# A change to a kernel

A Trainium2 kernel in raw Bass. Each change is traced through the code before it is run; then its result is given, and at the end why.

## The inputs

From the reference program:

~~~python
D_MODEL = 1024
BATCH = 1
SEQ = 1024
DEPTH = 1
PLE_DIM = 256
GDN_HEADS = 4
GDN_HEAD_DIM = 128
GDN_WIDTH = GDN_HEADS * GDN_HEAD_DIM
GDN_CONV = 4
GDN_CHUNK = 64
SB_HEADS = 8
SB_HEAD_DIM = 64
SB_WIDTH = SB_HEADS * SB_HEAD_DIM
SB_BLOCK = 128
D_MIX = GDN_WIDTH + SB_WIDTH
IN_COLS = 4 * GDN_WIDTH + 2 * GDN_HEADS + 3 * SB_WIDTH
N_GROUPS = 8
EXPERTS_PER_GROUP = 8
N_EXPERTS = N_GROUPS * EXPERTS_PER_GROUP
TOP_K = 2
D_EXPERT = D_MODEL // 4
MOE_BLOCK = 128
EPS = 1e-6
kernel_name = 'hybrid_gdn_stickbreak_hmoe_block'
_drawn_inputs = setup_inputs
def setup_inputs(seed: int = 0) -> dict:
    key = jax.random.key(seed)
    ks = jax.random.split(key, 22)
    f32 = jnp.float32
    def normal(k, shape, scale):
        return jax.random.normal(k, shape, f32) * scale
    def gain(k, shape):
        return 1.0 + 0.02 * jax.random.normal(k, shape, f32)
    return {
        'x': normal(ks[0], (BATCH, SEQ, D_MODEL), 1.0),
        'p': normal(ks[1], (DEPTH, BATCH, SEQ, PLE_DIM), 1.0),
        'ln_mix': gain(ks[2], (DEPTH, D_MODEL)),
        'w_in': normal(ks[3], (DEPTH, D_MODEL, IN_COLS), D_MODEL ** -0.5),
        'conv_w': normal(ks[4], (DEPTH, GDN_CONV, 3 * GDN_WIDTH), GDN_CONV ** -0.5),
        'a_log': jnp.log(jax.random.uniform(ks[5], (DEPTH, GDN_HEADS), f32, 1.0, 16.0)),
        'dt_bias': normal(ks[6], (DEPTH, GDN_HEADS), 0.1),
        'gdn_norm_w': gain(ks[7], (DEPTH, GDN_HEAD_DIM)),
        'sb_norm_w': gain(ks[8], (DEPTH, SB_HEAD_DIM)),
        'w_out': normal(ks[9], (DEPTH, D_MIX, D_MODEL), D_MIX ** -0.5),
        'ln_moe': gain(ks[10], (DEPTH, D_MODEL)),
        'w_router_group': normal(ks[11], (DEPTH, D_MODEL, N_GROUPS), D_MODEL ** -0.5),
        'b_router_group': normal(ks[12], (DEPTH, N_GROUPS), 0.01),
        'w_router_expert': normal(ks[13], (DEPTH, D_MODEL, N_EXPERTS), D_MODEL ** -0.5),
        'b_router_expert': normal(ks[14], (DEPTH, N_EXPERTS), 0.01),
        'w_expert_gate': normal(ks[15], (DEPTH, N_EXPERTS, D_MODEL, D_EXPERT), D_MODEL ** -0.5),
        'w_expert_up': normal(ks[16], (DEPTH, N_EXPERTS, D_MODEL, D_EXPERT), D_MODEL ** -0.5),
        'w_expert_down': normal(ks[17], (DEPTH, N_EXPERTS, D_EXPERT, D_MODEL), D_EXPERT ** -0.5),
        'ln_ple': gain(ks[18], (DEPTH, D_MODEL)),
        'w_ple_gate': normal(ks[19], (DEPTH, D_MODEL, D_MODEL), D_MODEL ** -0.5),
        'w_ple_proj': normal(ks[20], (DEPTH, PLE_DIM, D_MODEL), PLE_DIM ** -0.5),
        'ln_final': gain(ks[21], (D_MODEL,)),
    }
def setup_inputs(seed=0):
    import zlib
    import numpy as np
    out = dict(_drawn_inputs(seed))
    spreads = {}
    factors = {'a_log': 5.089,
     'dt_bias': 8.0,
     'gdn_norm_w': 5.471,
     'sb_norm_w': 3.176,
     'ln_moe': 3.077,
     'b_router_group': 6.598,
     'b_router_expert': 6.183,
     'ln_ple': 8.0,
     'ln_final': 2.748}
    for name, (base, spread) in spreads.items():
        noise = np.random.default_rng([zlib.crc32(name.encode()), seed]).standard_normal(out[name].shape)
        drawn = base * np.exp(spread * noise) if base else spread * noise
        out[name] = jnp.asarray(drawn.astype(out[name].dtype))
    for name, factor in factors.items():
        out[name] = (out[name] * factor).astype(out[name].dtype)
    return out
~~~

## The kernel

This version passes the check below. Parts that the changes do not touch are left out, as marked.

~~~python
import numpy as np
import concourse.bass as bass
from concourse import mybir
from contextlib import ExitStack
F32 = mybir.dt.float32
BF16 = mybir.dt.bfloat16
I32 = mybir.dt.int32
U32 = mybir.dt.uint32
ALU = mybir.AluOpType
ACT = mybir.ActivationFunctionType
AX = mybir.AxisListType
ds = bass.ds
P = 128
SEQ, D = 1024, 1024
NT = SEQ // P
KT = D // P
GH, GD, CONV = 4, 128, 4
GW = GH * GD
SH, SD = 8, 64
# ... lines 20 to 29 left out
NG, EPG, NE, DE, PLE = 8, 8, 64, 256, 256
EPS = 1e-6
BS = 32
NBLK = P // BS
def shape_constants():
    i = np.arange(P)
    row, col = i[:, None], i[None, :]
# ... lines 37 to 44 left out
def stage_front(nc, A, S):
# ... lines 46 to 52 left out
    ident, v_sb, mx = S["ident"], S["v_sb"], S["mx"]
# ... lines 54 to 59 left out
    with ExitStack() as ctx:
        sb = lambda n, s, d=F32: ctx.enter_context(nc.sbuf_tensor(n, s, d))
        pb = lambda n, s, d=F32: ctx.enter_context(nc.psum_tensor(n, s, d))
        sems = []
        def sem(n):
            sems.append(nc.alloc_semaphore(n))
            return sems[-1]
# ... lines 67 to 95 left out
        z_sb = mx[:, 0:NT // 2, :].rearrange("p a (b n) -> p (a b) n", b=2)
# ... lines 97 to 112 left out
        const_in, nh_done, ss_done, ms_done, rs_done, xn_done, tr_done, hT_done, taps_tr, taps_ok = (sem(n) for n in (
# ... lines 114 to 129 left out
        with nc.Block() as block:
            @block.sync
            def _(sp):
# ... lines 133 to 212 left out
            def _(pe):
# ... lines 214 to 292 left out
            def _(act):
# ... lines 294 to 357 left out
            def _(dve):
# ... lines 359 to 435 left out
                for c in range(NT):
                    s = c % 2
                    hs = slice(c * GH, (c + 1) * GH)
                    row = lambda n: row_b[:, s, n, :].rearrange("p (h i) -> p h i", h=GH)
# ... lines 440 to 469 left out
            def _(pool):
                pool.memset(neghalf[:], -0.5).then_inc(nh_done, 1)
                pool.wait_ge(nh_done, 1)
                for t in range(NT):
                    pool.wait_ge(ss_done, t + 1)
                    pool.tensor_scalar(rsx[:, t:t + 1], ssx[:, t:t + 1], 1.0 / D, EPS, ALU.mult, ALU.add).then_inc(ms_done, 1)
                    pool.wait_ge(ms_done, t + 1)
                    pool.tensor_tensor(rsx[:, t:t + 1], rsx[:, t:t + 1], neghalf[:], ALU.pow).then_inc(rs_done, 1)
# ... lines 478 to 487 left out
STRIPS = [[(t, n, c0, min(c0 + 512, (t + 1) * P), e) for n, t in enumerate(ts) for c0 in ((512, 0) if t >= 4 else (0,)) for e in range(2)]
          for ts in ROUNDS]
NS = len(STRIPS[0])
def stage_mixers(nc, A, S):
    ident, masks, dmask = S["ident"], S["masks"], S["dmask"]
    decay_qk, decay_kk = S["decay_qk"], S["decay_kk"]
    beta, col_kd, col_last, coef, col_q = S["beta"], S["col_kd"], S["col_last"], S["coef"], S["col_q"]
    w_o, nw, w_r, b_r, ln_row, z_sb = S["wide"], S["nw"], S["w_r"], S["b_r"], S["ln_row"], S["z_sb"]
    z_in, wo_in, nw_in, wo_ok, small_in = S["z_in"], S["wo_in"], S["nw_in"], S["wo_ok"], S["small_in"]
    v_sb, mx, x_diag = S["v_sb"], S["mx"], S["x_diag"]
# ... lines 498 to 502 left out
    assert len(STRIPS[1]) == NS and SH == NT and 2 * SD == P
    G = NT * NS
    at = lambda g: STRIPS[g // NS % 2][g % NS]
    with ExitStack() as ctx:
        sb = lambda n, s, d=F32: ctx.enter_context(nc.sbuf_tensor(n, s, d))
        pb = lambda n, s, d=F32: ctx.enter_context(nc.psum_tensor(n, s, d))
        sem = lambda n: ctx.enter_context(nc.semaphore(n))
# ... lines 510 to 524 stand in the diff
        OB = pb("OB", [P, 4, P])
        setup, own_ok = sem("m_setup"), sem("own_ok")
        qk_done, vt_done, kt_done, xt_done, XT_ok = (sem(n) for n in ("qk_done", "vt_done", "kt_done", "xt_done", "XT_ok"))
        y_done, z_done, ks_done, qs_done, vn_done, o_done, ds_done = (sem(n) for n in ("y_done", "z_done", "ks_done", "qs_done", "vn_done", "o_done", "ds_done"))
# ... lines 529 to 541 stand in the diff
            if n > 0:
                e.wait_ge(s, n)
        with nc.Block() as block:
            @block.sync
            def _(sp):
                def load_z(t):
                    sp.dma_start(z_sb[:, t % 2], z_v[:, t, :]).then_inc(z_in[t % 2], 16)
                load_z(0)
                load_z(1)
                sp.dma_start(nw[:, 0:1], A["gdn_norm_w"][0].rearrange("(p a) -> p a", a=1)).then_inc(nw_in, 16)
# ... lines 552 to 562 stand in the diff
                    if i % 2 and i // 2 + 2 < NT // 2:
                        sp.wait_ge(log_done, (i + 1) * NS)
# ... lines 565 to 570 stand in the diff
                    t, n, c0, c1, e = at(g)
                    i = g // NS
                    g2 = i // 2
                    if g % (2 * NS) == 0:
                        pe.wait_ge(head_in[g2 % 2], 16 * (g2 // 2 + 1))
                    if e == 0:
                        reach(pe, sig_done, g)
                    d = slice(e * SD, (e + 1) * SD)
                    pe.matmul(LB[e][:, 0:c1 - c0], qk_st[d, g2 % 2, 0, t * P:(t + 1) * P], qk_st[d, g2 % 2, 1, c0:c1],
                              start=True, stop=True).then_inc(log_done, 1)
                def transposes(g):
                    t, n, c0, c1, e = at(g)
                    pe.wait_ge(w_done, g + 1)
                    reach(pe, ev_done, g - 1)
# ... lines 585 to 600 stand in the diff
                    q, k, v = gst[:, s, 0:GH], gst[:, s, GH:2 * GH], gst[:, s, 2 * GH:3 * GH]
                    if piece == "xq":
                        pe.wait_ge(chunk_in[s], 16 * (i // 2 + 1))
                        reach(pe, O_ok, i)
                        for h in range(GH):
                            last = pe.transpose(GC[:, h, :], X[:, h, :], ident[:])
# ... lines 607 to 633 left out
                    elif piece[0] == "z":
                        n = int(piece[1])
# ... lines 636 to 639 left out
                        for h in range(GH):
                            if n == 1:
                                last = pe.matmul(GB[:, h, :], XT[:, h, :], Y[:, h, :], start=True, stop=True)
                            else:
# ... lines 644 to 649 stand in the diff
                        pe.wait_ge(kd_ok, i + 1)
                        for h in range(GH):
                            last = pe.matmul(GB[:, h, :], q[:, h, :], St[:, h, :], start=True, stop=True)
                        last.then_inc(qs_done, 1)
                    elif piece == "vn":
# ... lines 655 to 659 left out
                    elif piece == "ods":
                        pe.wait_ge(VN_ok, i + 1)
                        for h in range(GH):
                            last = pe.matmul(GA[:, h, :], kd[:, h, :], VN[:, h, :], start=True, stop=True)
                        last.then_inc(ds_done, 1)
# ... lines 665 to 671 stand in the diff
                        logits(g + 1)
                    if g < G:
                        for p in named(PE_AT, 2 * (g % NS)):
# ... lines 675 to 682 stand in the diff
            @block.scalar
            def _(act):
                flat = lambda x: x[:].rearrange("p h n -> p (h n)")
                def breaks(g):
                    t, n, c0, c1, e = at(g)
                    m = c1 - c0
                    act.wait_ge(log_done, g + 1)
                    reach(act, w_done, g - 1)
                    act.activation(rem[:, e, 0:m], LB[e][:, 0:m], ACT.Sigmoid, scale=-SD ** -0.5)
                    act.activation(brk[:, e, 0:m], LB[e][:, 0:m], ACT.Sigmoid, scale=SD ** -0.5).then_inc(sig_done, 1)
                def evacuate(g):
# ... lines 694 to 712 stand in the diff
                        act.activation(flat(Y), flat(GA), ACT.Copy).then_inc(Y_ok, 1)
                    if piece in ("xq", "y2"):
                        act.wait_ge(xt_done, i * LV + (1 if piece == "xq" else 2))
                        act.activation(flat(XT), flat(GC), ACT.Copy).then_inc(XT_ok, 1)
# ... lines 717 to 723 stand in the diff
                for g in range(G + 2):
                    if g < G:
                        breaks(g)
                        for p in named(ACT_AT, 2 * (g % NS)):
                            delta(p, g // NS)
                    if g >= NS and g % NS == 3:
                        attended(g // NS - 1)
# ... lines 731 to 737 left out
            def _(dve):
                dve.memset(St[:], 0.0).then_inc(setup, 1)
                for n in range(2):
                    dve.memset(Pm[:, n, SEQ:SEQ + 1], 0.0).then_inc(setup, 1)
                dve.wait_ge(setup, 3)
                dve.wait_ge(own_ok, 2)
                dve.wait_ge(mask_in, 16)
                def scan(g):
                    t, n, c0, c1, e = at(g)
                    m = c1 - c0
                    o = SEQ - (t + 1) * P
                    first = c1 == (t + 1) * P
                    dve.wait_ge(sig_done, g + 1)
                    if first:
                        reach(dve, w_done, g - 1)
                    else:
                        dve.wait_ge(scan_done, g - 1)
# ... lines 755 to 773 stand in the diff
                        reach(dve, S_ok, i)
                        dve.tensor_tensor(Sg[:], St[:], b3(col_last[:, hs]), ALU.mult).then_inc(Sg_ok, 1)
                    elif piece in ("x", "xT"):
                        n = 1 if piece == "x" else 2
                        dve.wait_ge(z_done, i * LV + n)
                        dve.wait_ge(XT_ok, i * LV + n)
                        to, of = (X, GB) if n == 1 else (XT, GC)
                        dve.copy_predicated(to[:], masks[:, n - 1, :].unsqueeze(1).to_broadcast([P, GH, P]), of[:]).then_inc(X_ok, 1)
                    elif piece == "v":
# ... lines 783 to 787 left out
                    elif piece == "r":
# ... lines 789 to 793 left out
                        dve.tensor_tensor(mx[:, i, 0:GW].rearrange("p (h n) -> p h n", h=GH), GB[:], b3(col_q[:, hs]), ALU.mult).then_inc(o_step, 1)
                    elif piece == "s":
                        dve.wait_ge(ds_done, i + 1)
                        dve.wait_ge(Sg_ok, i + 1)
                        dve.tensor_tensor(St[:], Sg[:], GA[:], ALU.add).then_inc(S_ok, 1)
                    elif piece == "o":
                        dve.wait_ge(o_done, i + 1)
                        dve.wait_ge(o_step, i + 1)
# ... lines 802 to 816 stand in the diff
                        delta(p, g // NS)
            @block.gpsimd
            def _(pool):
                def weights(g):
                    t, n, c0, c1, e = at(g)
                    m = c1 - c0
                    o = SEQ - (t + 1) * P
                    pool.wait_ge(scan_done, g + 1)
                    reach(pool, tr_done, g - 2)
                    pool.tensor_tensor(wt[:, g % 3, 0:m], brk[:, e, 0:m], Pm[:, e, o + c0 + 1:o + c1 + 1], ALU.mult).then_inc(w_done, 1)
                def begin(i):
# ... lines 828 to 830 left out
                    pool.tensor_tensor(blk(X[:]), x_diag[:, i * GH:(i + 1) * GH, :].unsqueeze(2).to_broadcast([P, GH, NBLK, BS]),
                                       blk(dmask[:].unsqueeze(1).to_broadcast([P, GH, P])), ALU.mult).then_inc(init_ok, 1)
                pool.wait_ge(dmask_in, 16)
                begin(0)
                pool.memset(own[:, 0:512 - P], 0.0).then_inc(own_ok, 1)
                pool.tensor_copy(own[:, 512 - P:], ident[:]).then_inc(own_ok, 1)
                pool.memset(nhalf[:], -0.5)
                for g in range(G):
# ... lines 839 to 841 left out
                    if k == 5 and i > 0:
                        pool.wait_ge(nss_ok, i)
                        pool.tensor_scalar(nss[:], nss[:], 1.0 / GD, EPS, ALU.mult, ALU.add).then_inc(nms_ok, 1)
                        pool.wait_ge(nms_ok, i)
                        pool.tensor_tensor(nss[:], nss[:], nhalf[:], ALU.pow).then_inc(nrs_ok, 1)
# ... lines 847 to 862 left out
def stage_output_projection(nc, A, S):
    ident, mx, lg_sb = (S[n] for n in ("ident", "mx", "lg_sb"))
    w_o, w_r, b_r, ln_row, z_sb = S["wide"], S["w_r"], S["b_r"], S["ln_row"], S["z_sb"]
    z_in, wo_ok, small_in = S["z_in"], S["wo_ok"], S["small_in"]
    NR = NG + NE
    HK = KT // 2
    x_v = A["x"][0].rearrange("(t p) d -> p t d", p=P)
    h_v = S["h_d"].rearrange("(t p) d -> p t d", p=P)
    with ExitStack() as ctx:
        sb = lambda n, s, d=F32: ctx.enter_context(nc.sbuf_tensor(n, s, d))
        pb = lambda n, s, d=F32: ctx.enter_context(nc.psum_tensor(n, s, d))
        sem = lambda n: ctx.enter_context(nc.semaphore(n))
        onehot, rank, npass, tab = S["onehot"], S["rank"], S["npass"], S["tab"]
        val, at_slot, slot_id, choice = S["val"], S["at_slot"], S["slot_id"], S["choice"]
        h_sb, x_sb = S["xg"], S["p_all"].rearrange("p t c -> p (t c)").rearrange("p (s d) -> p s d", s=2)
# ... lines 878 to 883 stand in the diff
        hT = sb("hT4", [P, KT, P])
        p_m = pb("p_m", [P, KT, P])
# ... lines 886 to 888 left out
        ps_rank = pb("ps_rank", [P, NT, NE])
        ps_cnt, p_tab = p_h[:, 0, 0:NE], p_m[:, HK, :]
        ps_of = lambda t: ps_rank[:, t, :] if t < NT - 1 else p_h[:, HK, 0:NE]
        i8, i64, steps = sb("i8", [P, NG]), sb("i64", [P, NE]), sb("r_steps", [P, SEQ // CAP])
        before, ones = sb("before", [P, P], BF16), sb("r_ones", [P, P], BF16)
# ... lines 894 to 897 left out
        empty, tabf = sb("r_empty", [P, 2 * NE]), sb("r_tabf", [P, 2, NE])
# ... lines 899 to 904 left out
        pT = z_sb[:, 0].rearrange("p (t k n) -> p t k n", t=EARLY, k=PT)
# ... lines 906 to 921 stand in the diff
                def load_rows(t, s):
# ... lines 923 to 929 left out
                def store_h(t, s):
                    sp.wait_ge(h_ok, t + 1)
                    sp.dma_start(h_v[:, t, :], h_sb[:, s]).then_inc(h_out[s], 16)
                for t in range(NT):
                    if t + 2 < NT:
                        sp.wait_ge(x_ok, t + 1)
# ... lines 936 to 939 left out
                    if t == NT - 1:
                        for k in range(PT):
                            sp.wait_ge(mm_done, NT - 1 + k)
                            sp.dma_start(w_p[:, k, :], A["w_ple_proj"][0].rearrange("(p k) c -> p k c", k=PT)[:, k, :]).then_inc(wp_in, 16)
                        sp.wait_ge(x_ok, NT)
# ... lines 945 to 950 left out
                for s in range(2):
                    sp.wait_ge(h_out[s], 16 * (NT // 2 + 1))
            @block.gpsimd
            def _(pool):
# ... lines 955 to 962 stand in the diff
                    pool.wait_ge(hs_ok, t + 1)
                    pool.tensor_scalar(hss[:, s:s + 1], hss[:, s:s + 1], 1.0 / D, EPS, ALU.mult, ALU.add).then_inc(hp_step, 1)
                    pool.wait_ge(hp_step, t + 1)
                    pool.tensor_tensor(hss[:, s:s + 1], hss[:, s:s + 1], nh[:, 0:1], ALU.pow).then_inc(hr_ok, 1)
                def constants():
                    exact = dict(allow_small_or_imprecise_dtypes=True)
                    pool.iota(i8[:], pattern=[[1, NG]], base=-NG, channel_multiplier=0, **exact).then_inc(rc_ok, 1)
                    pool.iota(i64[:], pattern=[[1, NE]], base=-NG * EPG - EPG, channel_multiplier=0, **exact).then_inc(rc_ok, 1)
# ... lines 971 to 986 left out
                def step(t, s, half_t, first, last):
                    if not last:
                        heads_rms(t + 1, 1 - s)
                    if first:
                        pool.wait_ge(gs_sum, 1)
                        pool.tensor_scalar(gss[:], gss[:], 1.0 / GD, EPS, ALU.mult, ALU.add).then_inc(gs_step, 1)
# ... lines 993 to 1008 left out
            def _(act):
                def head_squares(t, s, nth):
                    if nth is not None:
                        act.wait_ge(ms_sum, nth)
                    act.activation(msq[:, s], row(t, slice(GW, None)), ACT.Square).then_inc(msq_ok, 1)
# ... lines 1014 to 1022 stand in the diff
                        act.wait_ge(hs_ok, t)
                    act.activation(hsq, row(t), ACT.Square, accum_out=hss[:, s:s + 1]).then_inc(hs_ok, 1)
                def h_copy(t):
                    act.wait_ge(htr_done, t + 1)
                    act.activation(hT[:].rearrange("p k n -> p (k n)"), p_h[:].rearrange("p k n -> p (k n)"), ACT.Copy).then_inc(hT_ok, 1)
                def step(t, s, half_t, first, last):
                    if not first:
                        if not last:
                            head_squares(t + 1, 1 - s, t)
# ... lines 1032 to 1044 stand in the diff
                def copy_e(t, h):
                    act.wait_ge(ee_done, 2 * t + h + 1)
                    act.activation(half(e_first[:, t], h), p_x[:, h, :], ACT.Copy).then_inc(ee_ok, 1)
                act.wait_ge(ep_done, 1)
                act.activation(pT.rearrange("p t k n -> p (t k n)"), p_m[:, 0:EARLY * PT, :].rearrange("p k n -> p (k n)"), ACT.Copy).then_inc(epT_ok, 1)
                copy_e(0, 0)
                h_copy(NT - 1)
                copy_e(0, 1)
                copy_e(1, 0)
# ... lines 1054 to 1065 stand in the diff
                    dve.tensor_tensor(row(t), x_sb[:, s], p_x[:].rearrange("p a n -> p (a n)"), ALU.add).then_inc(x_ok, 1)
                def norm_h(t, s, nth):
                    dve.wait_ge(hr_ok, t + 1)
# ... lines 1069 to 1071 left out
                    dve.scalar_tensor_tensor(h_sb[:, s], row(t), hss[:, s:s + 1], ln_row[:], ALU.mult, ALU.mult).then_inc(h_ok, 1)
                def biases(t):
                    dve.wait_ge(r_done, t + 1)
                    dve.tensor_tensor(lg_sb[:, t, :], p_r[:], b_r[:], ALU.add).then_inc(lg_ok, 1)
                def gated_last():
                    g = row(NT - 1, slice(0, GW))
                    dve.wait_ge(gsq_ok, 1)
                    dve.tensor_reduce(gss[:], hsq[:, 0:GW].rearrange("p (h n) -> p h n", h=GH), AX.X, ALU.add).then_inc(gs_sum, 1)
                    dve.wait_ge(gs_ok, 1)
                    dve.tensor_tensor(g.rearrange("p (h n) -> p h n", h=GH), g.rearrange("p (h n) -> p h n", h=GH),
                                      gss[:].unsqueeze(2).to_broadcast([P, GH, GD]), ALU.mult).then_inc(gz_step, 1)
# ... lines 1083 to 1094 stand in the diff
                    links[0] += 1
                    dve.wait_ge(v, links[0])
                def first_of_max(x, m, out):
                    link(dve.tensor_reduce(m, x, AX.X, ALU.max))
                    link(dve.scalar_tensor_tensor(cand[:], x, m, i8[:], ALU.is_ge, ALU.mult))
                    link(dve.tensor_reduce(out, cand[:], AX.X, ALU.min))
                def choose_group(t):
                    at = slice(t, t + 1)
# ... lines 1103 to 1107 left out
                def choose(t):
                    at = slice(t, t + 1)
# ... lines 1110 to 1116 left out
                    dve.scalar_tensor_tensor(hot[:, t, :], i64[:], eid[:, 1:2], onehot[:, 0, t, :], ALU.is_equal, ALU.add).then_inc(hot_ok, 1)
# ... lines 1118 to 1120 left out
                def place(t):
                    dve.wait_ge(rank_done, t + 1)
                    dve.tensor_tensor(prod[:], onehot[:, :, t, :], ps_of(t).unsqueeze(1).to_broadcast([P, 2, NE]), ALU.mult).then_inc(rank_ok, 1)
                    dve.wait_ge(rank_ok, t + 1)
                    link(dve.tensor_reduce(rank[:, :, t], prod[:], AX.X, ALU.add))
                    dve.tensor_tensor(at_slot[:, :, t, :], slot_id[:].unsqueeze(1).to_broadcast([P, 2, P]),
                                      rank[:, :, t].unsqueeze(2).to_broadcast([P, 2, P]), ALU.is_equal).then_inc(slot_ok, 1)
# ... lines 1128 to 1133 left out
                def first_table():
                    dve.wait_ge(tab_done, 1)
                    link(dve.tensor_scalar(empty[:], p_tab, 0.0, FAR, ALU.is_equal, ALU.mult))
                    link(dve.scalar_tensor_tensor(tabf[:].rearrange("p a e -> p (a e)"), p_tab, -1.0, empty[:], ALU.add, ALU.add))
                    for e in range(2):
                        last = dve.tensor_copy(tab[e * CAP:(e + 1) * CAP, :, 0:NPAIR], tabf[e * CAP:(e + 1) * CAP, :, e::2])
                    last.then_inc(S["tab_ok"], 1)
                add_to_x(0, 0, 0)
# ... lines 1142 to 1154 stand in the diff
                place(NT - 4)
                choose_group(NT - 3)
# ... lines 1157 to 1171 left out
            def _(pe):
                def turn_g(t, first):
                    if not first:
                        pe.wait_ge(gT_ok, t)
# ... lines 1176 to 1188 stand in the diff
                                         start=k == 0, stop=k == KT - 1)
                    if k0 and h:
                        last.then_inc(mm_done, 1)
                def h_transposes(t, s):
                    pe.wait_ge(h_ok, t + 1)
                    for k in range(KT):
                        last = pe.transpose(p_h[:, k, :], h_sb[:, s, k::KT], ident[:])
# ... lines 1196 to 1216 left out
                        last.then_inc(tab_done, 1)
                def step(t, s, half_t, first, last):
# ... lines 1219 to 1236 stand in the diff
                        within(t - 2)
                    project(s, HK, 1)
                    if not first:
# ... lines 1240 to 1243 left out
                        earlier(t - 2)
                        within(t - 2)
# ... lines 1246 to 1251 stand in the diff
                    for t in range(EARLY):
                        for k in range(PT):
                            last = pe.transpose(p_m[:, PT * t + k, :], p_first[:, t, k::PT], ident[:])
                    last.then_inc(ep_done, 1)
                def embed(t, h):
                    pe.wait_ge(epT_ok, 1)
                    if t == 0:
                        pe.wait_ge(x_ok, NT)
# ... lines 1260 to 1285 left out
def stage_experts_and_embedding(nc, A, S):
    onehot, rank, npass, ident = S["onehot"], S["rank"], S["npass"], S["ident"]
# ... lines 1288 to 1290 left out
    with ExitStack() as ctx:
        sb = lambda n, s, d=F32: ctx.enter_context(nc.sbuf_tensor(n, s, d))
        pb = lambda n, s, d=F32: ctx.enter_context(nc.psum_tensor(n, s, d))
        sem = lambda n: ctx.enter_context(nc.semaphore(n))
# ... lines 1295 to 1299 left out
        xT = sb("xT", [P, 2, KT, P])
# ... lines 1301 to 1340 left out
        xt_done, xT_ok, gu_done, sg_ok, hs_ok, ht_done, hT_ok, y_done, ys_ok = (sem(n) for n in (
# ... lines 1342 to 1353 left out
        with nc.Block() as block:
            @block.sync
            def _(sp):
# ... lines 1357 to 1392 left out
            def _(pool):
# ... lines 1394 to 1446 left out
            def _(pe):
# ... lines 1448 to 1480 left out
                def one_pass(b):
                    n0 = b * NP
                    tokens(0, n0, b * NPS)
                    def first():
# ... lines 1485 to 1558 left out
            def _(act):
# ... lines 1560 to 1622 left out
            def _(dve):
# ... lines 1624 to 1667 left out
                def one_pass(b):
                    n0 = b * NP
                    take(0, n0)
                    def first():
# ... lines 1672 to 1695 left out
                def norm(t):
# ... lines 1697 to 1733 left out
def build_program(nc, A):
    dram = lambda n, s: nc.dram_tensor(n, s, F32, kind="Internal").ap()
    S = {"qkv_d": dram("qkv_d", [3 * GW, SEQ]), "sqk_d": dram("sqk_d", [2 * SW, SEQ]), "z_d": dram("z_d", [SEQ, GW]),
         "rows_d": dram("rows_d", [3 * TH, P]),
         "lb_d": dram("lb_d", [TH, NBLK, BS, BS]), "xb_d": dram("xb_d", [TH, NBLK, BS, BS]), "h_d": dram("h_d", [SEQ, D]), "y_d": dram("y_d", [2 * SEQ, D])}
    with ExitStack() as whole:
# ... lines 1740 to 1747 left out
        S["z_in"] = [late.enter_context(nc.semaphore(f"z_in{s}")) for s in range(2)]
# ... lines 1749 to 1806 left out
    arrays, A = {}, {}
# ... lines 1808 to 1810 left out
        A[name] = nc.dram_tensor(f"in_{name}", a.shape, mybir.dt.from_np(a.dtype), kind="ExternalInput").ap()
# ... lines 1812 to 1815 left out
~~~

## The check

Each version is built for the chip and then run in the instruction-level simulator with its race detector on. The run must end, and the outputs must be finite and agree with the reference within bounds. A version can fail by a data race, a semaphore race, a deadlock, NaN or inf, wrong values, a read of memory that it has not written, or a refusal by the build. The simulator fills memory that was never written with NaN and refuses most reads of bytes that still belong to an earlier tile.

## Change 1, to the kernel above

~~~diff
--- before.py
+++ after.py
@@ -510,15 +510,15 @@
         X, XT, Y = (sb(n, [P, GH, P]) for n in ("X", "XT", "Y"))
         QKT, vb, kd, R, VN = (sb(n, [P, GH, P]) for n in ("QKT", "vb", "kd", "Rr", "VN"))
         St, Sg = sb("St", [P, GH, P]), sb("Sg", [P, GH, P])
-        nsq = sb("nsq", [P, GW])
+        nsq = w_r[:].rearrange("p k n -> p (k n)")[:, 0:GW]
         nss = sb("nss", [P, GH])
         nhalf = sb("nhalf", [P, GH])
         rem = sb("rem", [P, 2, 512])
         brk = sb("brk", [P, 2, 512])
         Pm = sb("Pm", [P, 2, SEQ + 1])
         wt = sb("wt", [P, 3, 512])
-        wT = sb("wT", [P, 2, 512])
-        own = sb("own", [P, 512])
+        wT = sb("wT", [P, 2, 2, 512])
+        own = ln_row[:, 0:512]
         GA, GB, GC = (pb(n, [P, GH, P]) for n in ("GA", "GB", "GC"))
         LB = [pb(f"LB{i}", [P, 512]) for i in range(2)]
         TB = [pb(f"TB{i}", [P, 512]) for i in range(2)]
@@ -529,13 +529,13 @@
         QKT_ok, vb_ok, kd_ok, X_ok, R_ok, Sg_ok, S_ok = (sem(n) for n in (
             "QKT_ok", "vb_ok", "kd_ok", "X_ok", "R_ok", "Sg_ok", "S_ok"))
         Y_ok, VN_ok, O_ok, init_ok, o_step = (sem(n) for n in ("Y_ok", "VN_ok", "O_ok", "init_ok", "o_step"))
-        nsq_ok, nss_ok, nms_ok, nrs_ok, nz_step, nm_ok = (sem(n) for n in ("nsq_ok", "nss_ok", "nms_ok", "nrs_ok", "nz_step", "nm_ok"))
+        nsq_ok, nss_ok, nms_ok, nrs_ok, nm_ok = (sem(n) for n in ("nsq_ok", "nss_ok", "nms_ok", "nrs_ok", "nm_ok"))
         log_done, sig_done, scan_done, w_done, tr_done, ev_done, pv_done, at_done = (sem(n) for n in (
             "log_done", "sig_done", "scan_done", "w_done", "wtr_done", "ev_done", "pv_done", "at_done"))
         LV = 2
         PE_AT = {"y1": 0, "xq": 2, "z1": 5, "vt": 7, "y2": 9, "kt": 11, "z2": 13, "ks": 15, "vn": 18, "ods": 21}
-        ACT_AT = {"y1": 0, "xq": 2, "square": 4, "y2": 9, "vn": 18}
-        DVE_AT = {"scale0": 0, "q": 1, "gain": 1, "x": 2, "v": 3, "sum": 3, "k": 5, "xT": 6, "r": 7, "scale1": 8, "norm": 9, "s": 10, "o": 11}
+        ACT_AT = {"y1": 0, "xq": 2, "square": 4, "y2": 9, "scale0": 14, "vn": 18, "scale1": 22}
+        DVE_AT = {"q": 1, "gain": 1, "x": 2, "v": 3, "sum": 3, "k": 5, "xT": 6, "r": 7, "norm": 9, "s": 10, "o": 11}
         def named(table, pos):
             return [name for name, n in table.items() if n == pos]
         def reach(e, s, n):
@@ -552,11 +552,8 @@
                 for r in range(P // SD):
                     sp.dma_start(nw[r * SD:(r + 1) * SD, 1:2], A["sb_norm_w"][0].rearrange("(p a) -> p a", a=1)).then_inc(nw_in, 16)
                 sp.dma_start(w_o[:], A["w_out"][0].rearrange("(k p) c -> p k c", p=P)).then_inc(wo_in, 16)
-                sp.dma_start(w_r[:, :, 0:NG], A["w_router_group"][0].rearrange("(p k) c -> p k c", k=KT)).then_inc(small_in, 16)
-                sp.dma_start(w_r[:, :, NG:NG + NE], A["w_router_expert"][0].rearrange("(p k) c -> p k c", k=KT)).then_inc(small_in, 16)
                 sp.dma_start(b_r[:, 0:NG], A["b_router_group"][0:1, :].to_broadcast([P, NG])).then_inc(small_in, 16)
                 sp.dma_start(b_r[:, NG:NG + NE], A["b_router_expert"][0:1, :].to_broadcast([P, NE])).then_inc(small_in, 16)
-                sp.dma_start(ln_row[:], A["ln_moe"][0:1, :].to_broadcast([P, D])).then_inc(small_in, 16)
                 for i in range(NT - 2):
                     sp.wait_ge(S_ok, i + 1)
                     sp.dma_start(gst[:, i % 2], qkv_v[:, :, (i + 2) * P:(i + 3) * P]).then_inc(chunk_in[i % 2], 16)
@@ -565,6 +562,11 @@
                         sp.dma_start(qk_st[:, i // 2 % 2], sqk_v[:, :, i // 2 + 2, :]).then_inc(head_in[i // 2 % 2], 16)
                     sp.wait_ge(nm_ok, i + 1)
                     load_z(i + 2)
+                sp.wait_ge(nss_ok, NT - 1)
+                sp.dma_start(w_r[:, :, 0:NG], A["w_router_group"][0].rearrange("(p k) c -> p k c", k=KT)).then_inc(small_in, 16)
+                sp.dma_start(w_r[:, :, NG:NG + NE], A["w_router_expert"][0].rearrange("(p k) c -> p k c", k=KT)).then_inc(small_in, 16)
+                sp.wait_ge(scan_done, G)
+                sp.dma_start(ln_row[:], A["ln_moe"][0:1, :].to_broadcast([P, D])).then_inc(small_in, 16)
             @block.tensor
             def _(pe):
                 def logits(g):
@@ -585,16 +587,18 @@
                     for b in range((c1 - c0) // P):
                         last = pe.transpose(TB[e][:, b * P:(b + 1) * P], wt[:, g % 3, b * P:(b + 1) * P], ident[:])
                     last.then_inc(tr_done, 1)
-                def weighted(g):
-                    t, n, c0, c1, e = at(g)
+                def weighted(m):
+                    g = 2 * m
+                    t, n, c0, c1, _ = at(g)
                     if g % NS == 0:
                         reach(pe, at_done, g // NS)
-                    pe.wait_ge(ev_done, g + 1)
-                    m = (c1 - c0) // P
-                    h = g // (2 * NS) * 2 + e
-                    for b in range(m):
-                        last = pe.matmul(OB[:, n, e * SD:(e + 1) * SD], wT[:, e, b * P:(b + 1) * P], v_sb[:, c0 // P + b, h * SD:(h + 1) * SD],
-                                         start=g % NS == 0 and b == 0, stop=g % NS == NS - 1 and b == m - 1)
+                    pe.wait_ge(ev_done, g + 2)
+                    nb = (c1 - c0) // P
+                    for b in range(nb):
+                        for e in range(2):
+                            h = g // (2 * NS) * 2 + e
+                            last = pe.matmul(OB[e * SD:(e + 1) * SD, n, :], v_sb[:, c0 // P + b, h * SD:(h + 1) * SD], wT[:, m % 2, e, b * P:(b + 1) * P],
+                                             start=g % NS == 0 and b == 0, stop=g % NS == NS - 2 and b == nb - 1)
                     last.then_inc(pv_done, 1)
                 def delta(piece, i):
                     s = i % 2
@@ -644,6 +648,8 @@
                                 last = pe.matmul(GC[:, h, :], Y[:, h, :], XT[:, h, :], start=True, stop=True)
                         last.then_inc(z_done, 1)
                     elif piece == "ks":
+                        if i == 0:
+                            pe.wait_ge(setup, 3)
                         for h in range(GH):
                             last = pe.matmul(GA[:, h, :], k[:, h, :], St[:, h, :], start=True, stop=True)
                         last.then_inc(ks_done, 1)
@@ -665,7 +671,6 @@
                         for h in range(GH):
                             last = pe.matmul(GC[:, h, :], QKT[:, h, :], VN[:, h, :], start=True, stop=True)
                         last.then_inc(o_done, 1)
-                pe.wait_ge(setup, 3)
                 for g in range(G + 3):
                     if g < G and g % 2 == 0:
                         logits(g)
@@ -675,8 +680,8 @@
                             delta(p, g // NS)
                     if 2 <= g < G + 2:
                         transposes(g - 2)
-                    if g >= 3:
-                        weighted(g - 3)
+                    if g >= 4 and g % 2 == 0:
+                        weighted(g // 2 - 2)
                     if g < G:
                         for p in named(PE_AT, 2 * (g % NS) + 1):
                             delta(p, g // NS)
@@ -694,19 +699,27 @@
                     t, n, c0, c1, e = at(g)
                     m = c1 - c0
                     act.wait_ge(tr_done, g + 1)
-                    reach(act, pv_done, g - 1)
-                    act.activation(wT[:, e, 0:m], TB[e][:, 0:m], ACT.Copy).then_inc(ev_done, 1)
+                    reach(act, pv_done, g // 2 - 1)
+                    act.activation(wT[:, g // 2 % 2, e, 0:m], TB[e][:, 0:m], ACT.Copy).then_inc(ev_done, 1)
                 def attended(i):
                     ts = ROUNDS[i % 2]
                     c = slice(GW + i // 2 * P, GW + (i // 2 + 1) * P)
-                    act.wait_ge(pv_done, (i + 1) * NS)
+                    act.wait_ge(pv_done, (i + 1) * NS // 2)
                     if i % 2 == 0:
                         act.activation(mx[:, 0:3:2, c], OB[:, 0:2], ACT.Copy)
                         act.activation(mx[:, 6:8, c], OB[:, 2:4], ACT.Copy).then_inc(at_done, 1)
                     else:
                         act.activation(mx[:, 1, c], OB[:, 0], ACT.Copy)
                         act.activation(mx[:, 3:6, c], OB[:, 1:4], ACT.Copy).then_inc(at_done, 1)
+                def scale_w_o(k):
+                    act.wait_ge(wo_in, 16)
+                    act.wait_ge(nw_in, 48)
+                    last = act.activation(w_o[:, k, :], w_o[:, k, :], ACT.Copy, scale=nw[:, k // GH:k // GH + 1])
+                    if k == KT - 1:
+                        last.then_inc(wo_ok, 1)
                 def delta(piece, i):
+                    if piece[0:5] == "scale" and 1 <= i <= KT // 2:
+                        scale_w_o(2 * (i - 1) + int(piece[5]))
                     if piece[0] == "y":
                         n = int(piece[1])
                         act.wait_ge(y_done, i * LV + n)
@@ -717,7 +730,7 @@
                     if piece == "square" and i > 0:
                         act.wait_ge(O_ok, i)
                         reach(act, nss_ok, i - 1)
-                        act.activation(nsq[:], mx[:, i - 1, 0:GW], ACT.Square).then_inc(nsq_ok, 1)
+                        act.activation(nsq, mx[:, i - 1, 0:GW], ACT.Square).then_inc(nsq_ok, 1)
                     elif piece == "vn":
                         act.wait_ge(vn_done, i + 1)
                         act.activation(flat(VN), flat(GC), ACT.Copy).then_inc(VN_ok, 1)
@@ -755,19 +768,11 @@
                     place = own[:, 512 - m:] if first else rem[:, e, 0:m]
                     dve.tensor_tensor_scan(Pm[:, e, o + c0:o + c1][:, ::-1], rem[:, e, 0:m][:, ::-1], place[:, ::-1],
                                            Pm[:, e, o + c1:o + c1 + 1], ALU.mult, ALU.add if first else ALU.bypass).then_inc(scan_done, 1)
-                def scale_w_o(k):
-                    dve.wait_ge(wo_in, 16)
-                    dve.wait_ge(nw_in, 48)
-                    last = dve.tensor_scalar(w_o[:, k, :], w_o[:, k, :], nw[:, k // GH:k // GH + 1], None, ALU.mult)
-                    if k == KT - 1:
-                        last.then_inc(wo_ok, 1)
                 def delta(piece, i):
                     s = i % 2
                     hs = slice(i * GH, (i + 1) * GH)
                     b3 = lambda x: x.unsqueeze(2).to_broadcast([P, GH, P])
-                    if piece[0:5] == "scale" and 1 <= i <= KT // 2:
-                        scale_w_o(2 * (i - 1) + int(piece[5]))
-                    elif piece == "q":
+                    if piece == "q":
                         dve.wait_ge(qk_done, i + 1)
                         dve.tensor_tensor(QKT[:], GB[:], decay_qk[:, hs, :], ALU.mult).then_inc(QKT_ok, 1)
                     elif piece == "gain":
@@ -802,15 +807,15 @@
                         dve.tensor_tensor(mx[:, i, 0:GW], mx[:, i, 0:GW], GC[:].rearrange("p h n -> p (h n)"), ALU.add).then_inc(O_ok, 1)
                     elif piece == "sum" and i > 0:
                         dve.wait_ge(nsq_ok, i)
-                        dve.tensor_reduce(nss[:], nsq[:].rearrange("p (h n) -> p h n", h=GH), AX.X, ALU.add).then_inc(nss_ok, 1)
+                        dve.tensor_reduce(nss[:], nsq.rearrange("p (h n) -> p h n", h=GH), AX.X, ALU.add).then_inc(nss_ok, 1)
                     elif piece == "norm" and i > 0:
                         o = mx[:, i - 1, 0:GW]
                         dve.wait_ge(nrs_ok, i)
-                        dve.tensor_tensor(o.rearrange("p (h n) -> p h n", h=GH), o.rearrange("p (h n) -> p h n", h=GH),
-                                          nss[:].unsqueeze(2).to_broadcast([P, GH, GD]), ALU.mult).then_inc(nz_step, 1)
-                        dve.wait_ge(nz_step, i)
                         dve.wait_ge(z_in[1 - s], 16 * ((i - 1) // 2 + 1))
-                        dve.tensor_tensor(o, o, z_sb[:, 1 - s], ALU.mult).then_inc(nm_ok, 1)
+                        for h in range(GH):
+                            c = slice(h * GD, (h + 1) * GD)
+                            last = dve.scalar_tensor_tensor(o[:, c], o[:, c], nss[:, h:h + 1], z_sb[:, 1 - s, c], ALU.mult, ALU.mult)
+                        last.then_inc(nm_ok, 1)
                 for g in range(G):
                     scan(g)
                     for p in named(DVE_AT, g % NS):
@@ -878,6 +883,7 @@
         mT = S["w_p"].rearrange("p k n -> p (k n)").rearrange("p (s k n) -> p s k n", s=2, k=KT)
         nh = sb("o_nh", [P, SH])
         msq, hsq = S["e_first"][:, 0].rearrange("p (s n) -> p s n", s=2), S["e_first"][:, 1]
+        of_head = sb("of_head", [P, 2])
         mss = sb("mss", [P, 2, SH])
         gss = sb("gss", [P, GH])
         hss = sb("hss", [P, 2])
@@ -906,16 +912,16 @@
         p_first = z_sb[:, 1].rearrange("p (t c) -> p t c", t=EARLY)
         half = lambda x, h: x[:, h * 512:(h + 1) * 512]
         far_ok = sem("far_ok")
-        const_ok = sem("o_const")
+        const_ok, head_ok = sem("o_const"), sem("head_ok")
         msq_ok, ms_sum, ms_step, ms_ok, m_ok = (sem(n) for n in ("msq_ok", "ms_sum", "ms_step", "ms_ok", "m_ok"))
         gsq_ok, gs_sum, gs_step, gs_ok, gz_step, g_ok = (sem(n) for n in ("gsq_ok", "gs_sum", "gs_step", "gs_ok", "gz_step", "g_ok"))
-        gtr_done, str_done, gT_ok, sT_ok, mm_done, x_ok, hs_ok, hp_step, hr_ok, h_ok = (sem(n) for n in (
-            "gtr_done", "str_done", "gT_ok", "sT_ok", "mm_done", "x1_ok", "hs_ok", "hp_step", "hr_ok", "h_ok"))
+        gtr_done, rs_done, gT_ok, mm_done, x_ok, hs_ok, hp_step, hr_ok, h_ok = (sem(n) for n in (
+            "gtr_done", "hf_done", "gT_ok", "mm_done", "x1_ok", "hs_ok", "hp_step", "hr_ok", "h_ok"))
         htr_done, hT_ok, r_done, lg_ok = (sem(n) for n in ("htr_done", "hT4_ok", "r_done", "lg_ok"))
         x_in = [sem("o_x_in0"), sem("o_x_in1")]
         h_out = [sem("h_out0"), sem("h_out1")]
         row = lambda t, c=slice(None): mx[:, t, c]
-        heads = lambda t: mx[:, t, GW:].rearrange("p (h n) -> p h n", h=SH)
+        p_ss, p_rs = p_m[:, HK, 0:SH], p_m[:, HK:, :]
         with nc.Block() as block:
             @block.sync
             def _(sp):
@@ -955,8 +961,6 @@
                 pool.memset(nh[:], -0.5).then_inc(const_ok, 1)
                 pool.wait_ge(const_ok, 1)
                 def heads_rms(t, s):
-                    pool.wait_ge(ms_sum, t + 1)
-                    pool.tensor_scalar(mss[:, s], mss[:, s], 1.0 / SD, EPS, ALU.mult, ALU.add).then_inc(ms_step, 1)
                     pool.wait_ge(ms_step, t + 1)
                     pool.tensor_tensor(mss[:, s], mss[:, s], nh[:], ALU.pow).then_inc(ms_ok, 1)
                 def row_rms(t, s):
@@ -1014,9 +1018,6 @@
                 def copy_g(t, s):
                     act.wait_ge(gtr_done, t + 1)
                     act.activation(mT[:, s, 0:HK].rearrange("p k n -> p (k n)"), p_m[:, 0:HK].rearrange("p k n -> p (k n)"), ACT.Copy).then_inc(gT_ok, 1)
-                def copy_s(t, s):
-                    act.wait_ge(str_done, t + 1)
-                    act.activation(mT[:, s, HK:].rearrange("p k n -> p (k n)"), p_m[:, HK:].rearrange("p k n -> p (k n)"), ACT.Copy).then_inc(sT_ok, 1)
                 def h_squares(t, s):
                     act.wait_ge(x_ok, t + 1)
                     if t:
@@ -1032,13 +1033,11 @@
                         h_copy(t - 1)
                     if not last:
                         copy_g(t + 1, 1 - s)
-                        copy_s(t + 1, 1 - s)
                     h_squares(t, s)
                 head_squares(0, 0, None)
                 copy_g(0, 0)
                 head_squares(1, 1, None)
                 act.activation(hsq[:, 0:GW], row(NT - 1, slice(0, GW)), ACT.Square).then_inc(gsq_ok, 1)
-                copy_s(0, 0)
                 act.wait_ge(gs_sum, 1)
                 for t in range(NT):
                     step(t, t % 2, t // 2, t == 0, t == NT - 1)
@@ -1054,12 +1053,12 @@
                 copy_e(1, 1)
             @block.vector
             def _(dve):
-                def sum_heads(t, s):
-                    dve.wait_ge(msq_ok, t + 1)
-                    dve.tensor_reduce(mss[:, s], msq[:, s].rearrange("p (h n) -> p h n", h=SH), AX.X, ALU.add).then_inc(ms_sum, 1)
+                def mean_squares(t, s):
+                    dve.wait_ge(ms_sum, t + 1)
+                    dve.tensor_scalar(mss[:, s], p_ss, 1.0 / SD, EPS, ALU.mult, ALU.add).then_inc(ms_step, 1)
                 def norm_heads(t, s):
-                    dve.wait_ge(ms_ok, t + 1)
-                    dve.tensor_tensor(heads(t), heads(t), mss[:, s].unsqueeze(2).to_broadcast([P, SH, SD]), ALU.mult).then_inc(m_ok, 1)
+                    dve.wait_ge(rs_done, t + 1)
+                    dve.tensor_tensor(mT[:, s, HK:], row(t, slice(GW, None)).rearrange("p (k n) -> p k n", k=HK), p_rs, ALU.mult).then_inc(m_ok, 1)
                 def add_to_x(t, s, n):
                     dve.wait_ge(mm_done, t + 1)
                     dve.wait_ge(x_in[s], n * 16 + 16)
@@ -1083,12 +1082,15 @@
                     dve.wait_ge(gz_step, 1)
                     dve.wait_ge(z_in[1], 16 * (NT // 2))
                     dve.tensor_tensor(g, g, z_sb[:, 1], ALU.mult).then_inc(g_ok, 1)
+                for e in range(2):
+                    for h in range(2):
+                        dve.memset(of_head[h * SD:(h + 1) * SD, e:e + 1], float(e == h)).then_inc(head_ok, 1)
                 dve.wait_ge(small_in, 80)
-                sum_heads(0, 0)
+                mean_squares(0, 0)
                 norm_heads(0, 0)
-                sum_heads(1, 1)
+                mean_squares(1, 1)
+                gated_last()
                 norm_heads(1, 1)
-                gated_last()
                 links = [0]
                 def link(op):
                     op.then_inc(v, 1)
@@ -1142,13 +1144,13 @@
                 norm_h(0, 0, 0)
                 dve.wait_ge(rc_ok, 11)
                 for t in range(1, NT - 1):
-                    sum_heads(t + 1, 1 - t % 2)
+                    mean_squares(t + 1, 1 - t % 2)
                     if t >= 3:
                         place(t - 3)
-                    norm_heads(t + 1, 1 - t % 2)
                     if t >= 2:
                         choose_group(t - 2)
                         choose(t - 2)
+                    norm_heads(t + 1, 1 - t % 2)
                     add_to_x(t, t % 2, t // 2)
                     norm_h(t, t % 2, t // 2)
                     biases(t - 1)
@@ -1176,13 +1178,19 @@
                     for k in range(HK):
                         last = pe.transpose(p_m[:, k, :], row(t, slice(k * P, k * P + P)), ident[:])
                     last.then_inc(gtr_done, 1)
-                def turn_s(t, first):
-                    pe.wait_ge(m_ok, t + 1)
-                    if not first:
-                        pe.wait_ge(sT_ok, t)
-                    for k in range(HK, KT):
-                        last = pe.transpose(p_m[:, k, :], row(t, slice(k * P, k * P + P)), ident[:])
-                    last.then_inc(str_done, 1)
+                def head_sums(t):
+                    pe.wait_ge(msq_ok, t + 1)
+                    if t:
+                        pe.wait_ge(m_ok, t)
+                    for k in range(HK):
+                        last = pe.matmul(p_ss[:, 2 * k:2 * k + 2], msq[:, t % 2, k * P:k * P + P], of_head[:], start=True, stop=True)
+                    last.then_inc(ms_sum, 1)
+                def head_factors(t):
+                    pe.wait_ge(ms_ok, t + 1)
+                    for h in range(SH):
+                        last = pe.matmul(p_rs[h % 2 * SD:(h % 2 + 1) * SD, h // 2, :], mss[:, t % 2, h:h + 1].to_broadcast([P, SD]), ident[:],
+                                         start=True, stop=True)
+                    last.then_inc(rs_done, 1)
                 def project(s, k0, h):
                     for k in range(k0, k0 + HK):
                         last = pe.matmul(p_x[:, h, :], mT[:, s, k, :], w_o[:, k, h * 512:h * 512 + 512],
@@ -1219,18 +1227,21 @@
                     pe.wait_ge(gT_ok, t + 1)
                     if not first:
                         pe.wait_ge(x_ok, t)
+                    if not first and not last:
+                        head_sums(t + 1)
                     project(s, 0, 0)
                     project(s, 0, 1)
                     if first:
-                        turn_s(0, True)
+                        head_factors(0)
+                        head_sums(1)
                     else:
                         h_transposes(t - 1, 1 - s)
                     if not last:
                         if t == NT - 2:
                             pe.wait_ge(g_ok, 1)
                         turn_g(t + 1, False)
-                        turn_s(t + 1, False)
-                    pe.wait_ge(sT_ok, t + 1)
+                        head_factors(t + 1)
+                    pe.wait_ge(m_ok, t + 1)
                     project(s, HK, 0)
                     if last:
                         earlier(t - 2)
@@ -1246,6 +1257,8 @@
                 pe.wait_ge(wo_ok, 1)
                 pe.wait_ge(small_in, 80)
                 turn_g(0, True)
+                pe.wait_ge(head_ok, 4)
+                head_sums(0)
                 for t in range(NT):
                     step(t, t % 2, t // 2, t == 0, t == NT - 1)
                 def turn_p():
~~~

### Trace

**Step 1. The hunks in order.**
- Mixer buffers: `nsq` becomes a view of `w_r`, `own` a view of `ln_row`, and `wT` grows to `[P, 2, 2, 512]`.
- Tables: `nz_step` goes. `scale0`/`scale1` move from `DVE_AT` to `ACT_AT` at 14 and 22.
- SP: the `w_r` and `ln_row` loads move behind `nss_ok` and `scan_done`.
- PE: `weighted` handles a pair of strips and writes `OB` transposed; the `setup` wait moves into `ks`; the call becomes `weighted(g // 2 - 2)`.
- ACT: `evacuate`, `attended` and `scale_w_o` change. DVE: the norm becomes four `scalar_tensor_tensor`.
- Output stage: new `of_head`, `head_ok`, `rs_done`, `p_ss`, `p_rs`. Head sums and factors go through PE, and `turn_s`, `copy_s`, `sum_heads`, `heads`, `sT_ok`, `str_done` go.

**Step 2. The aliases.** `w_r` has 8 × 72 = 576 columns, so 512 fit. Squares run for i = 1..7; each DVE `sum` increments `nss_ok`, so `sp.wait_ge(nss_ok, NT - 1)` is met only after the last read of `nsq`. `own` is read by scans only; `scan_done` reaches G = 96 after the last one, and Pool's writes come before through `dve.wait_ge(own_ok, 2)`. Nothing in the mixers waits on `small_in`, so the late loads close no cycle. Five DMAs still give 80, the value that DVE and PE wait for before `ln_row`, `w_r` and `b_r`. Space is level in the mixers: wT +4096 bytes per partition, nsq −2048, own −2048.

**Step 3. Strips and pairing.** `attended` names four tiles per round, two below 4 and two above, so NS = 2·(1+1+2+2) = 12. Since `e` is the innermost loop, strips 2m and 2m+1 share t, n and c0, as `weighted(m)` assumes. Calls at g = 4, 6, …, 98 give m = 0..47, all 48 pairs. `pv_done` per round is 6, matching `(i + 1) * NS // 2`.

**Step 4. The `wT` slots.** Does `evacuate` overwrite a slot still being read? Strip 4 (m = 2) writes slot 0, last read by `weighted(0)`, which leaves `pv_done` at 1; the wait is 4//2−1 = 1. Strip 5 waits the same. A middle strip, 50 (m = 25), waits 24, which is `weighted(23)`. In the other direction, `ev_done >= 2m+2` covers both halves. Can this cycle? `weighted(m)` sits in PE trip 2m+4, behind `transposes(2m+2)`, which needs `ev_done` 2m+1; those evacuations need only `weighted(m-2)`. No cycle.

**Step 5. Flags in `OB`.** One bank, `[P, 4, P]`. Both e=0 and e=1 now set `start` at the first strip with b = 0, while tile 1 of the odd round has two blocks. Does the second start clear the first's bits? The Trainium skill's PSUM page limits the clearing to the bank × the 32-partition quadrants written. e=0 writes partitions 0–63 and e=1 writes 64–127, so they are disjoint. Later n find clear bits and overwrite, then accumulate. Two column tiles in one bank are also allowed there. `reach(pe, at_done, g // NS)` holds the next round: its `weighted` is in PE trip 12(i+1)+4, and `attended(i)` in ACT trip 12(i+1)+3 needs only PE trip +2.

**Step 6. Layout.** `lhsT` = v `[keys, 64]` and `rhs` = wT `[keys, queries]` give `[64, queries]`. So mx holds feature-major blocks at column GW + pair·128, the layout a projection operand needs. `w_o` row block 4 + pair has the same order, and `nw[:, 1:2]` repeats per 64 features.

**Step 7. `scale_w_o` on ACT.** Pieces run for i = 1..4, k = 0..7; positions 14 and 22 are even, so the printed `named(ACT_AT, 2 * (g % NS))` reaches them. The waits `wo_in` 16 and `nw_in` 48 (three loads) stay. The scale is a `[P, 1]` SBUF operand, which the ScalarE page permits. `wo_ok` fires on k = 7 behind seven earlier ACT instructions; ACT is strict FIFO.

**Step 8. `setup` and the norm.** PE needed `setup` only for `St`; `Pm` belongs to DVE and Pool. The first printed use of `St` on PE is `ks`, where the wait now stands. Part of the delta code is left out. In the norm, each head reads and writes its own 128 columns, with no reread that would need `nz_step`. `nss[:, h:h + 1]` is behind `nrs_ok`, and z behind `z_in`.

**Step 9. Head sums.** Are `of_head`'s bytes written first? Four memsets cover two halves × two columns, and PE waits `head_ok` 4. `p_ss[:, 2k:2k+2]` = msqᵀ·of_head is tokens × the two heads of block k, so eight columns are written before `ms_sum`. DVE reads one PSUM operand into `mss`; Pool touches SBUF only. `head_squares(2, 0, 1)` waits `ms_sum` 1, the last PE read of msq slot 0.

**Step 10. Head factors.** `lhsT` is mss broadcast to 64 columns and `rhs` is ident, so output `[64, tokens]` holds factor h. h%2 picks the half and h//2 the block: all of `p_rs` is written. `p_ss` lies inside `p_rs`, so could the factors land during DVE's read? `ms_step` → Pool → `ms_ok` → PE orders them. Could `head_sums(t+1)` hit bank B during `norm_heads(t)`? It waits `m_ok` t+1. `turn_g` uses the other bank of `p_m`.

**Step 11. `mT` and row reuse.** `norm_heads(t)` writes slot t%2, last read by `project` of t−2. `rs_done` comes from PE after those matmuls, which complete in program order. `mss` slot t%2 is rewritten after `ms_sum` t+1, behind `head_factors(t-2)`. `add_to_x(t)` overwrites mx only after `mm_done` t+1, which follows `head_sums(t)`, `turn_g(t)` and `m_ok`.

**Step 12. Deadlock by hand in the output stage.** Trip 0: PE runs `head_sums(0)`, the GDN projection, `head_factors(0)` (`ms_ok` 1), then `head_sums(1)` (`msq_ok` 2, `m_ok` 1). DVE goes mean 0, norm 0, mean 1, `gated_last`, norm 1. Pool's `step` does `heads_rms(1)` and then waits `gs_sum`; DVE issues mean 1 before the reduce, so both proceed. ACT issues `head_squares(1)` and the gated square before its `gs_sum` wait.

Trip 3: PE starts with `head_sums(4)`, needing `m_ok` 4 from DVE trip 2 and `msq_ok` 5, which ACT's trip 3 issues first. DVE does mean 4, place 0, choose 1, then norm 4, which needs `head_factors(4)` in the middle of PE trip 3. PE's `within(1)` needs choose 1, already earlier on DVE. Trip 6 does `head_sums(7)` and `head_factors(7)`; `g_ok` was signalled early. Trip 7 has neither, and waits `m_ok` 8. Counts end at eight each.

**Step 13. Leftovers.** No printed line uses the removed names. `turn_p` writes bank A after PE's `gT_ok` 8; `p_tab` comes after `m_ok` 8. `copy_e` rewrites `e_first` after PE's embedding, later than every `msq` read.

**Step 14. Weighing.** No fault followed from any step. The riskiest new access is `p_ss` lying inside `p_rs`, closed by `pe.wait_ge(m_ok, t)` and `pe.wait_ge(ms_ok, t + 1)`. The residual doubt is in left-out lines and the double start in `OB`. The forecast is a pass.

Verdict before the run: it passes the check (chance of passing: 87 in 100).

### Result

The version passed the check. It also gave the right result on a Trainium2 chip.

## Why change 1 passed

A near version failed with a data race:

~~~text
RaceCondition: Serialization hazard (Pool instruction with Q7 core 0 writing SBUF partitions 64-79 then Pool instruction with Q7 core 4 writing SBUF partitions 64-79): the earlier instruction is Pool instruction #162 and engine Pool is only synchronized with Pool instructions through #160 when the current instruction issues; two Q7 cores both reading, or both writing, the same 16 SBUF partitions at the same time can corrupt data and hang the Pool engine (seen on trn2 hardware). Make the Pool engine wait for the earlier instruction's completion before it issues the current one.
Earlier instruction:
[cut]
~~~

From that version to this one:

~~~diff
--- before.py
+++ after.py
@@ -913,5 +913,5 @@
         half = lambda x, h: x[:, h * 512:(h + 1) * 512]
         far_ok = sem("far_ok")
-        const_ok = sem("o_const")
+        const_ok, head_ok = sem("o_const"), sem("head_ok")
         msq_ok, ms_sum, ms_step, ms_ok, m_ok = (sem(n) for n in ("msq_ok", "ms_sum", "ms_step", "ms_ok", "m_ok"))
         gsq_ok, gs_sum, gs_step, gs_ok, gz_step, g_ok = (sem(n) for n in ("gsq_ok", "gs_sum", "gs_step", "gs_ok", "gz_step", "g_ok"))
@@ -959,10 +959,6 @@
             @block.gpsimd
             def _(pool):
-                pool.memset(of_head[:], 0.0).then_inc(const_ok, 1)
+                pool.memset(nh[:], -0.5).then_inc(const_ok, 1)
                 pool.wait_ge(const_ok, 1)
-                for e in range(2):
-                    pool.memset(of_head[e * SD:(e + 1) * SD, e:e + 1], 1.0).then_inc(const_ok, 1)
-                pool.memset(nh[:], -0.5).then_inc(const_ok, 1)
-                pool.wait_ge(const_ok, 4)
                 def heads_rms(t, s):
                     pool.wait_ge(ms_step, t + 1)
@@ -1087,4 +1083,7 @@
                     dve.wait_ge(z_in[1], 16 * (NT // 2))
                     dve.tensor_tensor(g, g, z_sb[:, 1], ALU.mult).then_inc(g_ok, 1)
+                for e in range(2):
+                    for h in range(2):
+                        dve.memset(of_head[h * SD:(h + 1) * SD, e:e + 1], float(e == h)).then_inc(head_ok, 1)
                 dve.wait_ge(small_in, 80)
                 mean_squares(0, 0)
@@ -1259,5 +1258,5 @@
                 pe.wait_ge(small_in, 80)
                 turn_g(0, True)
-                pe.wait_ge(const_ok, 4)
+                pe.wait_ge(head_ok, 4)
                 head_sums(0)
                 for t in range(NT):
~~~

The easiest place to break was filling `of_head`, whose second half starts at partition 64. The passing version fills it on VectorE with four disjoint `dve.memset(of_head[h * SD:(h + 1) * SD, e:e + 1], float(e == h)).then_inc(head_ok, 1)`, and `pe.wait_ge(head_ok, 4)` requires all four before `head_sums(0)`.

The near version filled it on Pool: a whole memset, `pool.wait_ge(const_ok, 1)`, two half memsets, then `nh`, with no wait until `const_ok` 4. Pool counts its cores from the operand's start partition, so in `of_head[64:128, 1:2]` core 0 writes partitions 64-79. In the full-height `nh` memset core 4 writes them. That is the message's pair: #162 is the `e` = 1 memset, the only changed Pool line whose core 0 writes partitions 64-79, and the synchronisation through #160 fits the single wait after the first memset. The buffers differ; the partitions clash.

The deciding rule is the message's: two cores may not both write the same 16 partitions at once. The Trainium skill's GPSIMD engine page adds that consecutive Pool instructions do not hold the cores together. Here Pool keeps only `pool.memset(nh[:], -0.5)`, followed by its wait, and the other printed Pool operands of this stage span all partitions from 0.

The `p_ss`/`p_rs` overlap is ordered by `ms_step`, `ms_ok`, `rs_done` and `m_ok`.

The trace in hindsight. The forecast was right. Steps 9 to 12 carried it: `head_ok` 4, the `p_ss`/`p_rs` order and the trips by hand. The recounts agree: 12 strips a round, 48 pairs, `pv_done` 6 a round, 5 × 16 = 80 on `small_in`, and 4096 bytes against 2048 + 2048. Step 9 closed the fill of `of_head` for PE, but no step asked whether consecutive Pool instructions put different cores on the same partitions, the near version's fault. Parts of steps 8 and 13 rested on left-out code. The pass settles, for this check, the doubts over that code and the double `start` in `OB`; the separate chip run also gave the right result.

To carry over. When a change fills part of a buffer on Pool from a non-zero start partition, work out which core serves each 16 partitions and check for a completion wait against neighbouring Pool instructions, even when they write different buffers.
